# A change to a kernel

A Trainium2 kernel in raw Bass. Each change is traced through the code before it is run; then its result is given, and at the end why.

## The inputs

From the reference program:

~~~python
D_MODEL = 2048
BATCH = 1
SEQ = 256
DEPTH = 1
MIX_WIDTH = D_MODEL
GROUP_WIDTH = MIX_WIDTH // 4
HEAD_DIM = 128
N_HEADS_PER_MIXER = GROUP_WIDTH // HEAD_DIM
CHUNK = 128
SHORT_CONV = 3
CONFORMER_CONV = 31
POOL_WINDOWS = (2, 4, 8, 16)
POOL_GROUP = GROUP_WIDTH // len(POOL_WINDOWS)
D_FF = ((8 * D_MODEL // 3 + 255) // 256) * 256
PLE_DIM = 256
EPS = 1e-6
A_COLS = 2 * GROUP_WIDTH
B_COLS = 3 * GROUP_WIDTH
C_COLS = 2 * GROUP_WIDTH
D_COLS = GROUP_WIDTH
IN_COLS = A_COLS + B_COLS + C_COLS + D_COLS
N_MIXERS = 4
N_SWA = (DEPTH + 3) // N_MIXERS
N_RWKV = (DEPTH + 2) // N_MIXERS
N_MLSTM = (DEPTH + 1) // N_MIXERS
N_FOX = DEPTH // N_MIXERS
SWA_HEAD_DIM = 64
SWA_HEADS = D_MODEL // SWA_HEAD_DIM
SWA_KV_HEADS = SWA_HEADS // 8
SWA_GROUP = SWA_HEADS // SWA_KV_HEADS
SWA_WIDTH = SWA_HEADS * SWA_HEAD_DIM
SWA_KV_WIDTH = SWA_KV_HEADS * SWA_HEAD_DIM
SWA_IN = 2 * SWA_WIDTH + 2 * SWA_KV_WIDTH
SWA_WINDOW = 128
SWA_BLOCK = 128
REL_BUCKETS = 32
RWKV_N_MIX = 6
def setup_inputs(seed=0):
    out = dict(first_inputs(seed))
    for name, value in second_inputs(seed + 1).items():
        if name != "x":
            out[name + "_2"] = value
    return out
def setup_inputs(seed=0):
    import zlib
    import numpy as np
    out = dict(_drawn_inputs(seed))
    spreads = {}
    factors = {'sgu_ln_g': 5.931,
     'sgu_ln_b': 8.0,
     'sgu_b': 4.144,
     'cf_conv_b': 4.358,
     'cf_ln_g': 3.477,
     'cf_ln_b': 8.0,
     'norm_ple_g': 7.846,
     'rel_bias_2': 2.821,
     'swa_norm_2': 4.48,
     'swa_q_gain_2': 8.0,
     'swa_k_gain_2': 8.0,
     'swa_sinks_2': 32.509}
    for name, (base, spread) in spreads.items():
        noise = np.random.default_rng([zlib.crc32(name.encode()), seed]).standard_normal(out[name].shape)
        drawn = base * np.exp(spread * noise) if base else spread * noise
        out[name] = __import__('jax').numpy.asarray(drawn.astype(out[name].dtype))
    for name, factor in factors.items():
        out[name] = (out[name] * factor).astype(out[name].dtype)
    return out
~~~

## The kernel

This version passes the check below. Parts that the changes do not touch are left out, as marked.

~~~python
import numpy as np
from contextlib import ExitStack
import concourse.bass as bass
import concourse.mybir as mybir
F32 = mybir.dt.float32
F32R = mybir.dt.float32r
ALU = mybir.AluOpType
ACT = mybir.ActivationFunctionType
AX = mybir.AxisListType.X
P = 128
D = 2048
S = 256
# ... lines 13 to 29 left out
UNITS = [(8, e) for e in "adadaaaa"]
# ... lines 31 to 41 left out
PLE_UNIT = len(UNITS)
# ... lines 43 to 47 left out
START = [sum(n for n, _ in UNITS[:u]) for u in range(len(UNITS) + 1)]
# ... lines 49 to 54 left out
class Block:
# ... lines 56 to 61 left out
    def split(self, *p):
        return self.v0 + self.plan.index(p)
# ... lines 64 to 67 left out
def quad(kind, q):
    return [(kind, q)]
# ... lines 70 to 79 left out
PAIR_AT = {0: dict(add=1, m1=12, mix=19, gate=20, silu=21, **SUMS),
           1: dict(hidden=1, turn=2, m1=12, mix=19, gate=20, low=21, silu=21, put=9, fetch=12, **SUMS),
           2: dict(hidden=1, sums=4, turn=5, m1=12, mix=19, gate=20, low=21, silu=21, put=10, fetch=13, **SUMS),
           3: dict(hidden=1, turn=2, m1=12, sums_high=17, mix=19, gate=20, sums_low=21, low=21, silu=21, put=9, fetch=12,
                   **SUMS)}
DOWN_AT = [dict(hidden=1, turn=3, low=13, m1=14, mix=15, mixed_gate=16, bank=18, mixed_up=19, put=9, fetch=11),
# ... lines 86 to 92 left out
SO_AT = [dict(scale=2, turn=4, gated=12, high=14, low=14, m1=13, mix=17, mixed_gate=18, mixed_up=19, bank=19, put=10, fetch=10),
# ... lines 94 to 100 left out
def split_order():
    order, s = [], 0
    starts = {b.raw: b for b in BLOCKS}
    while s < CHUNKS:
# ... lines 105 to 110 left out
        for p in b.plan:
            if p[0] == "n":
                order.append(("n", s + b.loads.index(p), None))
            else:
                order.append((p[0], s + b.loads.index(("g", p[1])), s + b.loads.index(("u", p[1]))))
        s += len(b.loads)
    return order
SPLITS = split_order()
# ... lines 119 to 130 left out
for _block in BLOCKS:
    if "summed" in _block.at:
        BY_DMA += [(_block.raw + _block.loads.index(("g", _q)), _block.raw + _block.loads.index(("u", _q))) for _q in _block.quads]
# ... lines 134 to 136 left out
for _block in BLOCKS:
    for _q, _i in _block.at.get("summed", {}).items():
        SUMMED_AT[_block.v0 + _i] = (_block.raw + _block.loads.index(("g", _q)), _block.raw + _block.loads.index(("u", _q)))
# ... lines 140 to 156 left out
LAST_CHUNK[PLE_UNIT] = OWN[START[PLE_UNIT] + 13] + 1
# ... lines 158 to 160 left out
HALVES = "d" + "fx" + "xx" * 3 + "d" + "dx" + "aa" + "xx" + "dd" + "aa" + "xx"
H_MIX, H_X, H_VEC, H_INIT, H_PZ, H_PO, H_CB, H_CN, H_OA = 0, 1, 9, 10, 12, 14, 16, 18, 20
M_HC, M_SC, M_BG = range(3)
H_SWA = len(HALVES)
HALVES += "xx"
H_Q, H_PV = {}, {}
for _v in range(2, 9):
    if _v >= 5:
        H_PV[_v - 5, 2] = len(HALVES); HALVES += "a"
    if 4 <= _v <= 7:
        H_PV[_v - 4, 0] = len(HALVES); HALVES += "a"
    if _v <= 5:
        H_Q[_v - 2] = len(HALVES); HALVES += "aa"
    if 4 <= _v <= 7:
        H_PV[_v - 4, 1] = len(HALVES); HALVES += "a"
T_FFN, T_HID, T_PLE, T_SWA, T_K, T_OG = 0, 4, 15, 19, 22, 23
def low_count(n):
    return n + 1 - (n >= T_K)
ROUNDS = ((0, 0, 8, 1), (1, 0, 4, 2), (1, 4, 4, 2))
ATT = START[SWA_UNIT]
BY_ACT = range(24, 72)
POOL_LOW = [ATT + 26 + 8 * g + i for g in range(4) for i in (0, 3, 6)]
CONV_CHUNKS = [s for s in range(26, 60) if s not in (42, 56, 57)]
BY_PRODUCT = (27, 29, 31, 33, 35, 36, 38, 40, 44, 46, 48, 49, 51, 53, 54, 58)
def bucket_rows():
    n = np.arange(3 * P)
    dist = n - (P - 1)
    valid = (dist >= 0) & (dist < P)
    dd = np.where(valid, dist, 0)
    exact = 16
    large = exact + (np.log(np.maximum(dd, 1).astype(np.float32) / exact) / np.log(P / exact)
                     * (32 - exact)).astype(np.int32)
    bucket = np.where(dd < exact, dd, np.minimum(large, 31))
    rows = np.zeros((33, 3 * P), np.float32)
    rows[bucket[valid], n[valid]] = 1.0
    rows[32, ~valid] = MASKED
    return rows
def pool_counts():
    return np.array([[min(t + 1, w) for w in WINDOWS for t in range(16)]], np.float32)
def build(nc, x, p, norm_mix_g, w_in, sgu_ln_g, sgu_ln_b, sgu_w, sgu_b, sc_conv_w, cf_conv_w,
          cf_conv_b, cf_ln_g, cf_ln_b, pool_w, pool_scale, w_out, norm_ffn_g, w_gate, w_up, w_down,
          norm_ple_g, w_ple_gate, w_ple_proj, final_norm_g, rel_bias, swa_norm, swa_w_in,
          swa_q_gain, swa_k_gain, swa_sinks, swa_w_out, buckets, counts, out, bias_rows):
    def rows(w):
        return w.rearrange("l (k p) n -> p (l k) n", p=P)
    win_v, wout_v, wg_v, wu_v, wd_v = map(rows, (w_in, w_out, w_gate, w_up, w_down))
    wpg_v, wpp_v, swi_v, swo_v = map(rows, (w_ple_gate, w_ple_proj, swa_w_in, swa_w_out))
# ... lines 208 to 213 stand in the diff
    with ExitStack() as ctx:
        def sb(name, shape, dt=F32):
            return ctx.enter_context(nc.sbuf_tensor(name, shape, dt))
        def bank(name):
            return ctx.enter_context(nc.psum_tensor(name, [P, 512], F32))
        def sem(name):
            return ctx.enter_context(nc.semaphore(name))
        w_raw = sb("w_raw", [P, RAW, CK, CW])
        w_hi = sb("w_hi", [P, SPL, CK, CW], F32R)
        w_lo = sb("w_lo", [P, SPL, CK, CW], F32R)
        with ExitStack() as first:
            yh, yl = (first.enter_context(nc.sbuf_tensor(n, [P, KT, S], F32R)) for n in ("yh", "yl"))
        with ExitStack() as second:
            third_bias = second.enter_context(nc.sbuf_tensor("third_bias", [P, D], F32))
            prob = [second.enter_context(nc.sbuf_tensor(f"prob{i}", [P, 1024], F32)) for i in range(2)]
            other_bias = second.enter_context(nc.sbuf_tensor("other_bias", [P, D], F32))
            prob += [second.enter_context(nc.sbuf_tensor(f"prob{i}", [P, 1024], F32)) for i in range(2, 4)]
        oh, ol = sb("oh", [P, KT, S], F32R), sb("ol", [P, KT, S], F32R)
        hh, hl = sb("hh", [P, KT, S], F32R), sb("hl", [P, KT, S], F32R)
        resid = sb("resid", [P, T, D])
        wide = sb("wide", [P, T, D])
        gates = sb("gates", [P, 4, CW])
        tile = [gates[:].rearrange("p i n -> p (i n)")[:, 1024 * i:1024 * (i + 1)] for i in range(2)]
        tile += [sb(f"tile{i}", [P, 1024]) for i in range(2, 4)]
        with ExitStack() as first:
            y_sums_hi, y_sums_lo = (first.enter_context(nc.sbuf_tensor(n, [P, TRIPLES, 4, P], F32R))
                                    for n in ("y_sums_hi", "y_sums_lo"))
            h_sums_hi, h_sums_lo = (first.enter_context(nc.sbuf_tensor(n, [P, PAIRS_OF_DOWN, 4, P], F32R))
                                    for n in ("h_sums_hi", "h_sums_lo"))
            h_wide = first.enter_context(nc.sbuf_tensor("h_wide", [P, PAIRS_OF_DOWN, 4, P], F32))
        tile += [sb(f"tile{i}", [P, 1024]) for i in range(4, 8)]
        big = sb("big", [P, D])
        def tok(i):
            return tile[i][:].rearrange("p (t n) -> p t n", t=T)
        def feat(i):
            return tile[i][:].rearrange("p (k n) -> p k n", k=4)
        ident = sb("ident", [P, P])
        vec = sb("vec", [P, 114])
        cw = sb("cw", [P, TAPS * 4])
        gfs = sb("gfs", [P, KT])
        gqk = sb("gqk", [P, 1])
        sinks = sb("sinks", [P, 32])
        neg_sinks = sb("neg_sinks", [P, 32])
        rcount = sb("rcount", [P, 4, 16])
        first16 = sb("first16", [P, 4, 16])
        minus_half = sb("minus_half", [P, 16])
# ... lines 260 to 288 left out
        raw_in = [sem(f"raw_in{i}") for i in range(RAW)]
        hi_ready = sem("hi_ready")
        lo_ready = sem("lo_ready")
        used = sem("used")
        left = {"a": sem("left_act"), "d": sem("left_dve")}
        tp_ready = sem("tp_ready")
        tp_left = {"a": sem("tp_left_act"), "d": sem("tp_left_dve")}
        feat_hi = sem("feat_hi")
        x0_high = sem("x0_high")
        w0_half = sem("w0_half")
        consts = sem("consts")
        masked = sem("masked")
        prod = sem("prod")
        squares = sem("squares")
        want = sem("want")
        eps_done = sem("eps_done")
        got = sem("got")
        vstep = sem("vstep")
        conv = sem("conv")
        lag_product = sem("lag_product")
        mix_blocks = sem("mix_blocks")
        mix_out = sem("mix_out")
        mixed_in = sem("mixed_in")
        mix_copied = sem("mix_copied")
        gated_conv = sem("gated_conv")
        mix_hi = sem("mix_hi")
        mix_ready = sem("mix_ready")
        bias_psum = sem("bias_psum")
        bias_sb = sem("bias_sb")
        sgu_ready = sem("sgu_ready")
        sgu_sum = sem("sgu_sum")
        oa_ready = sem("oa_ready")
        pooled = sem("pooled")
        x1_ready = sem("x1_ready")
        q_squares = sem("q_squares")
        scores = sem("scores")
        scored = sem("scored")
        smax = sem("smax")
        expd = sem("expd")
        gate_scaled = sem("gate_scaled")
        og_ready = sem("og_ready")
        last_bank = sem("last_bank")
        last_sums = sem("last_sums")
        blocks_done = sem("blocks_done")
        turned = sem("turned")
        low_by_pool = sem("low_by_pool")
        p_blocks = sem("p_blocks")
# ... lines 336 to 341 stand in the diff
        y_sums = sem("y_sums")
        y_sums_high = sem("y_sums_high")
        y_sums_low = sem("y_sums_low")
        w_sums = sem("w_sums")
        proj_out = sem("proj_out")
        proj_in = sem("proj_in")
        tops_copied = sem("tops_copied")
        tops_added = [sem(f"tops_added{i}") for i in range(2)]
        m1_copied = sem("m1_copied")
        mixed_up = sem("mixed_up")
        gate_sum = sem("gate_sum")
        silu_done = sem("silu_done")
        up_sum = sem("up_sum")
        h_sums = sem("h_sums")
        h_sums_high = sem("h_sums_high")
        h_sums_low = sem("h_sums_low")
        mixed_added = sem("mixed_added")
        def wait_left(eng, u):
            e = UNITS[u][1]
            n = sum(1 for _, o in UNITS[:u + 1] if o == e)
            eng.wait_ge(left[e], n)
        def wait_unit(eng, u):
            eng.wait_ge(used, LAST_CHUNK[u])
        def wait_low(eng, v):
            s = SPLITS[v][1]
            if s in POOL_LOW:
                eng.wait_ge(low_by_pool, POOL_LOW.index(s) + 1)
            else:
                eng.wait_ge(lo_ready, v + 1 - sum(1 for i in POOL_LOW if OWN[i] < v))
        def wait_raw_read(eng, s):
            wait_low(eng, LAST_READ[s])
            if s in LAST_SUM:
                eng.wait_ge(w_sums, LAST_SUM[s])
        def taker(h):
            return "a" if HALVES[h] == "a" else "d"
        def wait_half_left(eng, h):
            n = sum(1 for i in range(h + 1) if taker(i) == taker(h))
            eng.wait_ge(tp_left[taker(h)], n)
        def wait_half(eng, h):
            eng.wait_ge(tp_ready, h + 1)
        def hi_count(h):
            return sum(1 for i in range(h + 1) if HALVES[i] == "x")
        def bank_of(h):
            return (sp if h in (H_X + 2, H_X + 3, H_X + 6, H_X + 7) else tp)[h % 2]
        def before(h):
            if h in (H_MIX, H_X, H_X + 2, H_X + 3):
                return None
# ... lines 389 to 408 left out
            (big[:, 512:1024], sgu_ln_b.rearrange("l h d -> l (h d)").partition_broadcast(P)),
            (sinks[:], swa_sinks.partition_broadcast(P)),
            (first16[:].rearrange("p g t -> p (g t)"), counts.partition_broadcast(P)),
        ]
        def turn_buffers(n):
            if n < T_PLE:
                return tile[2][:], tile[3][:]
            if n < T_K:
                i = 2 * ((n - T_PLE) % 2)
                return tile[2 + i][:], tile[3 + i][:]
            if n == T_K:
                return wide[:, 0, 1024:], wide[:, 0, 1024:]
            i = (n - T_OG) % 2
            return tile[(5, 3)[i]][:], tile[(5, 3)[i]][:]
        def bias_of(g):
            return (big, other_bias, third_bias)[g % 3][:].rearrange("p (h n) -> p h n", h=HG)
        out_t = wide[:].rearrange("p t n -> p (t n)").rearrange("p (k n) -> p k n", k=KT)
        def turned_tile(n):
            return turn_buffers(n)[1].rearrange("p (q k t n) -> p k t q n", q=4, k=4, t=T)
        mixed = [wide[:, 0, 1024 * i:1024 * (i + 1)] for i in range(2)]
        lag_tile = [wide[:, 1, 1024 * i:1024 * (i + 1)].rearrange("p (k n) -> p k n", k=4) for i in range(2)]
        def mixed_tile(i):
            return mixed[i % 2].rearrange("p (q k t n) -> p k t q n", q=4, k=4, t=T)
        def quarters(dst):
            return dst.rearrange("p k (t q n) -> p k t q n", t=T, q=4)
        def conv_operands(lag, f):
            col = 4 * (TAPS - 1 - lag) + f
            return feat(0)[:, f, 0:S - lag], cw[:, col:col + 1], vec[:, V_CB + f:V_CB + f + 1]
        def weight_sums(a, b):
            i = BY_DMA.index((a, b))
            return wide[:, i % 2].rearrange("p (i n) -> p i n", i=4)
        def sums_of(v):
            kind, a, b = SPLITS[v]
            if (a, b) in BY_DMA:
                return weight_sums(a, b)[:, 2:4] if kind == "t" else weight_sums(a, b)[:, 0:2]
            return w_raw[:, (b if kind == "t" else a) % RAW]
        block = ctx.enter_context(nc.Block())
        @block.sync
        def _(sp_):
            def load(s, view, k, col):
                if s >= RAW:
                    wait_raw_read(sp_, s - RAW)
                sp_.dma_start(w_raw[:, s % RAW], view[:, bass.ds(k, CK), bass.ds(col, CW)]).then_inc(
                    raw_in[s % RAW], 16)
            def move(n, freed=None):
                if freed is not None:
                    sp_.wait_ge(turned, 64 * n)
# ... lines 456 to 471 stand in the diff
            def fetch_mixed(i):
                sp_.wait_ge(mix_out, 16 * (i + 1))
                from_quarters(mixed[i % 2], parked_m[i], mixed_in)
            def put_probs(n):
                sp_.wait_ge(p_blocks, n + 1)
                sp_.dma_start(parked_p[n % 4][:, :], prob[n % 4][:]).then_inc(p_out[n % 4], 16)
            def fetch_probs(n):
                sp_.wait_ge(p_out[n % 4], 16 * (n // 4 + 1))
                from_quarters(prob[n % 4], parked_p[n % 4], p_in[n % 4])
            for c in range(8):
                cols = slice(S * c, S * (c + 1))
                sp_.dma_start(resid[:, :, cols], x_v[:, :, cols]).then_inc(x_in[c], 16)
                load(c, win_v, CK * c, CW * IN_ORDER[0])
            for dst, src in small_loads:
                sp_.dma_start(dst, src).then_inc(params_in, 16)
            for u in range(1, 8):
                for c in range(8):
                    load(START[u] + c, win_v, CK * c, CW * IN_ORDER[u])
                    if 8 * u + c in (28, 44, 52):
                        put_mixed((28, 44, 52).index(8 * u + c))
                    if 8 * u + c in (30, 46, 54):
                        fetch_mixed((30, 46, 54).index(8 * u + c))
            for j in range(NG):
                load(START[PROJ_UNIT + j], wpp_v, 0, CW * j)
            for j in range(NG):
                for c in range(8):
                    load(START[OUT_UNIT + j] + c, wout_v, OUT_ROWS[c], CW * j)
                    if j >= 2 and c == 4:
                        move(T_FFN + j - 2)
            def proj(j):
                return wide[:, :, CW * j:CW * (j + 1)], parked_w[j].rearrange("p (t n) -> p t n", t=T)
            def put_proj(j):
                wait_left(sp_, PROJ_UNIT + j)
                sp_.dma_start(proj(j)[1], proj(j)[0]).then_inc(proj_out, 16)
            def fetch_proj(j):
                wait_low(sp_, SPLITS.index(("s",) + BY_DMA[-1]))
                sp_.dma_start(proj(j)[0], proj(j)[1]).then_inc(proj_in, 16)
            def load_block(b, of_role, row, col_of_role, n=None):
                for i, p in enumerate(b.loads):
                    role = int(p[0] == "u" or p[:2] == ("n", 1))
                    load(b.raw + i, of_role[role], row + CK * p[-1], col_of_role[role])
                    if i == b.at.get("put"):
                        put(n)
                    if i == b.at.get("fetch"):
                        fetch(n)
            for n, (i, c) in enumerate(WOVEN):
                load(START[FFN_UNIT] + n, (wg_v, wu_v)[i], CK * c, 0)
                if n in (4, 12):
                    move(T_FFN + 2 + n // 8)
                if n in (1, 6, 9, 14):
                    put_proj((1, 6, 9, 14).index(n))
            for m in range(1, 4):
                load_block(PAIR[m], (wg_v, wu_v), 0, (CW * m, CW * m), T_HID + m - 1)
            for r in range(2):
                for e in range(2):
                    load_block(DOWNS[r][e], (wd_v, wd_v), r * KT, (CW * 2 * e, CW * (2 * e + 1)), T_HID + 4 * r + 3)
                for m in range(4 * r + 4, min(4 * r + 8, PAIRS)):
                    load_block(PAIR[m], (wg_v, wu_v), 0, (CW * m, CW * m), T_HID + m - 1)
            for n, (d, c) in enumerate(TAIL):
                load(START[DOWN_UNIT[2]] + n, wd_v, 2 * KT + CK * c, CW * d)
                if n == 12:
                    move(T_HID + PAIRS - 1)
# ... lines 534 to 548 stand in the diff
                    move(T_SWA + 1, freed=T_PLE + 3)
            for s in range(BY_ACT[0]):
                v, c = divmod(s, 8)
                load(ATT + s, swi_v, CK * c, CW * SWA_ORDER[v])
                if s == 4:
                    move(T_SWA + 2, freed=T_SWA)
            put(T_K)
            fetch(T_K)
            for n in range(9):
                put_probs(n)
                fetch_probs(n)
            put_probs(9)
            put(T_OG)
            fetch_probs(9)
            fetch(T_OG)
            put_probs(10)
            fetch_probs(10)
            put_probs(11)
            put(T_OG + 1)
            fetch_probs(11)
            fetch(T_OG + 1)
            for e, b in enumerate(OUT_PAIRS):
                for i, p in enumerate(b.loads):
                    role = int(p[0] == "u" or p[:2] == ("n", 1))
                    load(b.raw + i, swo_v, CK * p[-1], CW * (2 * e + role))
                    if e == 0 and i == 5:
                        put(T_OG + 2)
                    if e == 0 and i == 6:
                        fetch(T_OG + 2)
                    if i == b.at.get("put"):
                        put(T_OG + 3)
                    if i == b.at.get("fetch"):
                        fetch(T_OG + 3)
            for j in range(NG - 1):
                wait_left(sp_, SO_UNIT + j)
                sp_.dma_start(out_v[:, :, CW * j:CW * (j + 1)], resid[:, :, CW * j:CW * (j + 1)]).then_inc(stored, 16)
            for t in range(T):
                sp_.wait_ge(last_sums, t + 1)
                sp_.dma_start(out_v[:, t, 3 * CW:], resid[:, t, 3 * CW:]).then_inc(stored, 16)
            sp_.wait_ge(stored, 16 * (NG - 1 + T))
        @block.gpsimd
        def _(pool):
            pool.memset(ident[:], 0.0).then_inc(consts, 1)
            pool.memset(minus_half[:], -0.5).then_inc(consts, 1)
            pool.wait_ge(consts, 2)
            pool.affine_select(out=ident[:], in_=ident[:], compare_op=ALU.not_equal, fill=1.0, base=0,
                               pattern=[[-1, P]], channel_multiplier=1).then_inc(consts, 1)
# ... lines 596 to 636 left out
            wait_left(pool, PLE_UNIT + 3)
# ... lines 638 to 655 left out
        def _(act):
# ... lines 657 to 663 left out
            def split_high(v):
                kind, a, b = SPLITS[v]
                s = b if kind in "ut" else a
                if kind in "ngu":
                    act.wait_ge(raw_in[s % RAW], 16 * (s // RAW + 1))
                if kind == "t":
                    act.wait_ge(w_sums, W_SUMS[a, b] - 1)
                if kind == "s":
# ... lines 672 to 674 left out
                if kind == "u":
                    act.activation(w_hi[:, v % SPL, 1], w_raw[:, s % RAW, 1], ACT.Copy).then_inc(hi_ready, 1)
                else:
                    src = sums_of(v) if kind in "ts" else w_raw[:, s % RAW]
                    act.activation(w_hi[:, v % SPL], src, ACT.Copy).then_inc(hi_ready, 1)
            def copy_tops(b, q):
                g, u = b.raw + b.loads.index(("g", q)), b.raw + b.loads.index(("u", q))
                i = BY_DMA.index((g, u))
# ... lines 683 to 686 left out
                if i >= 2:
                    wait_low(act, SPLITS.index(("s",) + BY_DMA[i - 2]))
# ... lines 689 to 706 left out
            def turned_high(n, dst, gains=None):
                act.wait_ge(turned, 64 * (n + 1))
# ... lines 709 to 717 left out
            def ple_turned_high(j):
                turned_high(T_PLE + j, yh[:, 4 * j:4 * j + 4], vec[:, V_PLE + 4 * j:V_PLE + 4 * j + 4])
            def swa_turned_high(j):
                turned_high(T_SWA + j, hh[:, 4 * j:4 * j + 4], gfs[:, 4 * j:4 * j + 4])
            def keys():
                act.wait_ge(turned, 64 * (T_K + 1))
# ... lines 724 to 736 left out
            def conv_product(lag):
                n = BY_PRODUCT.index(CONV_CHUNKS[lag])
                if n == 0:
                    act.wait_ge(mix_copied, M_HC + 1)
                if n >= 2:
                    act.wait_ge(conv, 4 * (CONV_CHUNKS.index(BY_PRODUCT[n - 2]) + 1))
# ... lines 743 to 756 left out
            for u in range(8):
                for c in range(8):
# ... lines 759 to 777 left out
                    if s + 1 in BY_PRODUCT:
                        conv_product(CONV_CHUNKS.index(s + 1))
# ... lines 780 to 861 left out
                act.wait_ge(gate_sum, m)
                for t in range(T):
                    last = act.activation(tok(0)[:, t], tok(0)[:, t], ACT.Silu, scale=rf[:, t:t + 1])
                last.then_inc(silu_done, 1)
            def h_sums_to_high(r):
                act.wait_ge(h_sums, 4 * r + 4)
                act.activation(h_sums_hi[:], h_wide[:], ACT.Copy).then_inc(h_sums_high, 1)
            def pair(m):
                b = PAIR[m]
                for i in range(len(b.plan)):
                    for q in b.at.get("copied", {}).get(i, ()):
                        copy_tops(b, q)
                    split_high(b.v0 + i)
                    if i == b.at.get("sums_high"):
                        h_sums_to_high(m // 4)
                    if i == b.at.get("low"):
                        hidden_high(m - 1)
                    if i == b.at["m1"]:
                        copy_m1(b)
                    if i == b.at["silu"]:
                        gate(m)
            def down(r, e):
                b = DOWNS[r][e]
                for i in range(len(b.plan)):
                    split_high(b.v0 + i)
                    if i == b.at.get("low"):
                        hidden_high(4 * r + 3)
                    if i == b.at["m1"]:
                        copy_m1(b)
            first_pair()
            for m in range(1, 4):
                pair(m)
            for r in range(2):
                for e in range(2):
                    down(r, e)
                for m in range(4 * r + 4, min(4 * r + 8, PAIRS)):
                    pair(m)
            for n in range(len(TAIL)):
                split(START[DOWN_UNIT[2]] + n)
                if n == 9:
                    hidden_high(PAIRS - 1)
                if n in (14, 16, 22):
                    d = (14, 16, 22).index(n)
                    wait_left(act, DOWN_UNIT[2] + d)
                    square(2, d)
                if n in (19, 22):
                    ple_turned_high((19, 22).index(n))
# ... lines 909 to 920 stand in the diff
                    if j == 0:
                        act.wait_ge(got, R_PLE + 1)
                    else:
                        act.wait_ge(x1_ready, j)
                    take(PLE_UNIT + j, tok(0), ACT.Sigmoid, rp)
                if n in (18, 20, 28):
                    j = (18, 20, 28).index(n)
                    act.wait_ge(x1_ready, j + 1)
                    square(3, j)
                if n in (23, 27):
                    swa_turned_high((23, 27).index(n))
            def exp(g, r):
                n = 3 * g + r
                _, h0, nh, nk = ROUNDS[r]
                act.wait_ge(smax, n + 1)
                sv = tile[(2, 6)[n % 2]][:].rearrange("p (h n) -> p h n", h=nh)
                for i in range(nh):
                    act.activation(sv[:, i], sv[:, i], ACT.Exp, bias=negm[:, n, i:i + 1],
                                   accum_out=ssum[:, n, i:i + 1])
                act.activation(ssink[:, n, 0:nh], ssink[:, n, 0:nh], ACT.Exp).then_inc(expd, 1)
            def keep_output(g, r):
                t, h0, nh, _ = ROUNDS[r]
                h = H_PV[g, r]
                wait_half(act, h)
                dst = out_t[:, 4 * g + h0 // 2:4 * g + (h0 + nh) // 2, P * t:P * (t + 1)]
                src = tp[h % 2][:, 0:HD * nh].rearrange("p (q k n) -> p k q n", q=4, n=32)
                act.activation(dst.rearrange("p k (q n) -> p k q n", q=4), src, ACT.Copy).then_inc(tp_left["a"], 1)
            def og_high(g):
                act.wait_ge(og_ready, g + 1)
                q = slice(4 * g, 4 * g + 4)
                act.activation(oh[:, q], out_t[:, q], ACT.Copy).then_inc(turned_hi, 1)
            for v in range(9):
                for c in range(8):
                    split(START[SWA_UNIT + v] + c)
                    if 8 * v + c + 6 in BY_ACT:
                        load(ATT + 8 * v + c + 6)
                    if (v, c) == (0, 2):
                        swa_turned_high(2)
                    if (v, c) == (0, 3):
                        act.wait_ge(x1_ready, 3)
                        take(PLE_UNIT + 3, tok(0), ACT.Sigmoid, rp)
                    if (v, c) == (0, 4):
                        act.wait_ge(x1_ready, 4)
                        square(3, 3)
                    if (v, c) == (0, 5):
                        high(H_SWA, hh[:, 12:16], gfs[:, 12:16])
                    if (v, c) in ((0, 7), (1, 0)):
# ... lines 968 to 1015 left out
        def _(dve):
# ... lines 1017 to 1024 left out
            def split_low(v):
                kind, a, b = SPLITS[v]
                s = b if kind in "ut" else a
                dve.wait_ge(hi_ready, v + 1)
                if kind == "u":
                    dve.tensor_tensor(w_lo[:, v % SPL, 1], w_raw[:, s % RAW, 1], w_hi[:, v % SPL, 1].bitcast(F32),
                                      ALU.subtract).then_inc(lo_ready, 1)
                else:
                    src = sums_of(v) if kind in "ts" else w_raw[:, s % RAW]
# ... lines 1034 to 1040 left out
            def sum_weights(a, b):
                g, u, n = w_raw[:, a % RAW], w_raw[:, b % RAW], W_SUMS[a, b]
                if (a, b) in BY_DMA:
                    i, into = BY_DMA.index((a, b)), weight_sums(a, b)
# ... lines 1045 to 1072 left out
            def turn(n, src):
                into = turn_buffers(n)[0].rearrange("p (r k t n) -> p k t r n", r=4, k=4, t=T)
                last = dve.transpose(into, src.rearrange("p t (k r n) -> p k t r n", k=4, r=4))
                last.then_inc(blocks_done, 1)
            def turned_low(n, dst, hi, gains=None):
# ... lines 1078 to 1086 left out
                last.then_inc(turned_lo, 1)
# ... lines 1088 to 1090 left out
            def ple_turned_low(j):
                q = slice(4 * j, 4 * j + 4)
                turned_low(T_PLE + j, yl[:, q], yh[:, q], vec[:, V_PLE + 4 * j:V_PLE + 4 * j + 4])
# ... lines 1094 to 1096 left out
            def add_resid(u, j):
                wait_unit(dve, u)
                for t in range(T):
                    cols = resid[:, t, CW * j:CW * (j + 1)]
                    last = dve.tensor_tensor(cols, acc[u % 2][t], cols, ALU.add)
                last.then_inc(left["d"], 1)
            def request(k, count):
                dve.wait_ge(squares, count)
# ... lines 1105 to 1114 left out
            def conv_steps(lag):
                if CONV_CHUNKS[lag] in BY_PRODUCT:
                    n = BY_PRODUCT.index(CONV_CHUNKS[lag])
# ... lines 1118 to 1129 left out
            for u in range(8):
                for c in range(8):
# ... lines 1132 to 1174 left out
                    if s in CONV_CHUNKS:
                        if s == CONV_CHUNKS[0]:
                            dve.wait_ge(mix_copied, M_HC + 1)
                        conv_steps(CONV_CHUNKS.index(s))
# ... lines 1179 to 1267 left out
            for j in range(NG):
                for c in range(8):
# ... lines 1270 to 1285 left out
                    if j and c == 3:
                        add_resid(OUT_UNIT + j - 1, j - 1)
# ... lines 1288 to 1322 left out
            def mix(b):
                m5, m6, m7 = tp[1][:], sp[0][:], sp[1][:]
                dve.wait_ge(used, b.v0 + max(b.plan.index(p) for p in b.plan if p[0] == "s") + 1)
# ... lines 1326 to 1352 left out
            def sum_h(r):
                if r < 2:
                    a_ = turn_buffers(T_HID + 4 * r)[1].rearrange("p (q c k t n) -> p c k t q n", q=4, c=2, k=2, t=T)
# ... lines 1356 to 1388 left out
            def first_pair():
                for c in range(16):
# ... lines 1391 to 1393 left out
                    if c == 3:
                        add_resid(OUT_UNIT + 3, 3)
# ... lines 1396 to 1402 left out
                    if c in (6, 7, 8, 10, 11):
                        sum_y((6, 7, 8, 10, 11).index(c))
# ... lines 1405 to 1434 left out
                    if i == b.at.get("hidden"):
                        hidden(4 * r + 3)
                    if i == b.at.get("add"):
                        add_bank(DOWNS[r][0], 1, n)
                    if i == b.at.get("turn"):
                        turn_hidden(4 * r + 3)
                    if i == b.at.get("low"):
                        hidden_low(4 * r + 3)
                    if i == b.at["mix"]:
                        mix(b)
                    if i == b.at["mixed_gate"]:
                        add_mixed_gate(b, 2 * e)
                    if i == b.at["mixed_up"]:
                        add_mixed_up(b, 2 * e + 1)
                    if i == b.at["bank"]:
                        add_bank(b, 2 * e, n + (1 if gate_first else 2))
            first_pair()
            for m in range(1, 4):
                pair(m)
            for r in range(2):
                for e in range(2):
                    down(r, e)
                for m in range(4 * r + 4, min(4 * r + 8, PAIRS)):
                    pair(m)
            for n in range(len(TAIL)):
                split(START[DOWN_UNIT[2]] + n)
                if n == 3:
                    hidden(PAIRS - 1)
                if n == 4:
                    turn_hidden(PAIRS - 1)
                if n == 9:
                    hidden_low(PAIRS - 1)
                if n in (13, 15, 21):
                    d = (13, 15, 21).index(n)
                    add_resid(DOWN_UNIT[2] + d, d)
                if n in (14, 16, 22):
                    d = (14, 16, 22).index(n)
                    wait_left(dve, DOWN_UNIT[2] + d)
                    turn(T_PLE + d, resid[:, :, CW * d:CW * (d + 1)])
                if n in (19, 22):
                    ple_turned_low((19, 22).index(n))
            def add_gated(j):
                wait_left(dve, PLE_UNIT + j)
                if j == 0:
                    dve.wait_ge(proj_in, 16 * NG)
                step(dve.tensor_tensor(tok(0), tok(0), wide[:, :, CW * j:CW * (j + 1)], ALU.mult))
                cols = resid[:, :, CW * j:CW * (j + 1)]
# ... lines 1482 to 1496 stand in the diff
                if n in (18, 20, 28):
                    j = (18, 20, 28).index(n)
                    dve.wait_ge(x1_ready, j + 1)
                    turn(T_SWA + j, resid[:, :, CW * j:CW * (j + 1)])
                if n in (23, 27):
                    swa_turned_low((23, 27).index(n))
            def query_stats(g):
                dve.wait_ge(q_squares, g + 1)
                dve.tensor_reduce(ms[:, R_Q + g, :], tile[5][:].rearrange("p (h n) -> p h n", n=HD), AX,
                                  ALU.add).then_inc(want, 1)
            def turn_probs(g, r):
                n = 3 * g + r
                dve.wait_ge(expd, n + 1)
                if n >= 4:
                    wait_half(dve, H_PV[divmod(n - 4, 3)])
                dve.transpose(prob[n % 4][:].rearrange("p (r b n) -> p b r n", r=4, n=32),
                              tile[(2, 6)[n % 2]][:].rearrange("p (b r n) -> p b r n", r=4, n=32)).then_inc(p_blocks, 1)
            def softmax_max(g, r):
                n = 3 * g + r
                t, h0, nh, nk = ROUNDS[r]
                dve.wait_ge(scores, n + 1)
                if r == 0:
                    dve.wait_ge(got, R_Q + g + 1)
                    dve.wait_ge(bias_tile[g % 3], 16 * (g // 3 + 1))
                if n >= 2:
                    dve.wait_ge(p_blocks, n - 1)
                w = P * nk
                sv = tile[(2, 6)[n % 2]][:].rearrange("p (h n) -> p h n", h=nh)
                bias = bias_of(g)
                for i in range(nh):
                    src = sp[i % 2][:, w * (i // 2):w * (i // 2) + w]
                    h = h0 + i
                    last = dve.scalar_tensor_tensor(sv[:, i], src, rs[:, R_Q + g, 8 * t + h:8 * t + h + 1],
                                                    bias[:, h, 0:w][:, ::-1], ALU.mult, ALU.add)
                last.then_inc(scored, 1)
                dve.wait_ge(scored, n + 1)
                step(dve.tensor_reduce(smx[:, n, 0:nh], sv, AX, ALU.max))
                of_group = slice(HG * g + h0, HG * g + h0 + nh)
                step(dve.scalar_tensor_tensor(negm[:, n, 0:nh], smx[:, n, 0:nh], -1.0, neg_sinks[:, of_group],
                                              ALU.mult, ALU.min))
                dve.tensor_tensor(ssink[:, n, 0:nh], sinks[:, of_group], negm[:, n, 0:nh], ALU.add).then_inc(smax, 1)
            def denominators(g, r):
                n = 3 * g + r
                _, h0, nh, _ = ROUNDS[r]
                den = rden[:, 3 * g + (r > 0), h0:h0 + nh]
                dve.wait_ge(expd, n + 1)
# ... lines 1543 to 1552 left out
            def gated(g):
                wait_half_left(dve, H_PV[g, 2])
                dve.wait_ge(turned, 64 * (T_OG + g + 1))
# ... lines 1556 to 1560 left out
            def og_low(g):
                dve.wait_ge(turned_hi, T_OG + g + 1)
                q = slice(4 * g, 4 * g + 4)
                dve.tensor_tensor(ol[:, q], out_t[:, q], oh[:, q].bitcast(F32), ALU.subtract).then_inc(turned_lo, 1)
# ... lines 1565 to 1665 left out
        def _(pe):
# ... lines 1667 to 1814 left out
            def first_pair():
                for c in range(16):
                    i, k = WOVEN[c]
                    if c in (0, 2, 4, 12):
                        pe.wait_ge(turned_lo, T_FFN + k // 2 + 1)
                    chunk(START[FFN_UNIT] + c, FFN_UNIT + i, k, yh, yl)
            def block(b, xh, xl, sums_hi, sums_lo, before, by_bank=None):
# ... lines 1822 to 1844 left out
                for i, p in enumerate(b.plan):
                    v = b.v0 + i
                    kind, q = p[0], p[-1]
# ... lines 1848 to 1854 left out
                    if kind == "n":
# ... lines 1856 to 1860 left out
                    if kind == "g":
                        product(m1, tokens(q, 0, 0), v, 0)
                        last = product(gate_[0], tokens(q, 1, 0), v, 1)
                    if kind == "u":
                        last = product(up[0], sums(q, 2), v, 1)
                    if kind == "t":
                        product(m7, sums(q, 1), v, 0)
                        last = product(m6, sums(q, 0), v, 1)
                    if kind == "s":
# ... lines 1870 to 1879 left out
            def down(r, e):
                b = DOWNS[r][e]
                late = min(i for i, p in enumerate(b.plan) if p[0] == "n" and p[-1] >= 6)
                def before(i, p):
                    if e == 0 and i == 0:
                        pe.wait_ge(turned_lo, T_HID + 4 * r + 3)
                    if e == 0 and i == late:
                        pe.wait_ge(turned_lo, T_HID + 4 * r + 4)
# ... lines 1888 to 1898 left out
            for n, (d, c) in enumerate(TAIL):
                if n == 0:
                    pe.wait_ge(turned_lo, T_HID + PAIRS - 1)
                if n == 8:
                    pe.wait_ge(turned_lo, T_HID + PAIRS)
                chunk(START[DOWN_UNIT[2]] + n, DOWN_UNIT[2] + d, c, hh, hl)
            for n, (j, c) in enumerate(DOWN):
                if j == 0 and c in (0, 2, 4, 6):
                    pe.wait_ge(turned_lo, T_PLE + c // 2 + 1)
                chunk(START[PLE_UNIT] + n, PLE_UNIT + j, c, yh, yl)
# ... lines 1909 to 1938 left out
            for v in range(9):
                for c in range(8):
                    u = SWA_UNIT + v
                    if v == 0 and c in (0, 2, 4):
                        pe.wait_ge(turned_lo, T_SWA + c // 2 + 1)
# ... lines 1944 to 1964 left out
            def before_out(i, p):
                if i == 0:
                    pe.wait_ge(turned_lo, low_count(T_OG + 1))
                if p == ("n", 0, 4):
                    pe.wait_ge(turned_lo, low_count(T_OG + 2))
                if p == ("n", 0, 6):
                    pe.wait_ge(turned_lo, low_count(T_OG + 3))
# ... lines 1972 to 1981 left out
def kernel(**inputs):
# ... lines 1983 to 1988 left out
    for name in _INS:
        a = _np.ascontiguousarray(inputs[name])
        arrays[f"in_{name}"] = a
        args.append(nc.dram_tensor(f"in_{name}", a.shape, _mybir.dt.from_np(a.dtype), kind="ExternalInput").ap())
    for name, a in (("buckets", bucket_rows()), ("counts", pool_counts())):
        arrays[f"const_{name}"] = a
        args.append(nc.dram_tensor(f"const_{name}", a.shape, _mybir.dt.float32, kind="ExternalInput").ap())
    out = nc.dram_tensor("out", (1, S, D), _mybir.dt.float32, kind="ExternalOutput").ap()
    bias_rows = nc.dram_tensor("bias_rows", (32, 3 * P), _mybir.dt.float32, kind="Internal").ap()
# ... lines 1998 to 2000 left out
~~~

## The check

Each version is built for the chip and then run in the instruction-level simulator with its race detector on. The run must end, and the outputs must be finite and agree with the reference within bounds. A version can fail by a data race, a semaphore race, a deadlock, NaN or inf, wrong values, a read of memory that it has not written, or a refusal by the build. The simulator fills memory that was never written with NaN and refuses most reads of bytes that still belong to an earlier tile.

## Change 1, to the kernel above

~~~diff
--- before.py
+++ after.py
@@ -208,6 +208,7 @@
     x_v = x.rearrange("b (t p) n -> p (b t) n", p=P)
     out_v = out.rearrange("b (t p) n -> p (b t) n", p=P)
     parked = nc.dram_tensor("parked", (P, 1024), F32, kind="Internal").ap()
+    parked_odd = nc.dram_tensor("parked_odd", (P, 1024), F32, kind="Internal").ap()
     parked_w = [nc.dram_tensor(f"parked_w{i}", (P, 1024), F32, kind="Internal").ap() for i in range(NG)]
     parked_m = [nc.dram_tensor(f"parked_m{i}", (P, 1024), F32, kind="Internal").ap() for i in range(3)]
     parked_p = [nc.dram_tensor(f"parked_p{i}", (P, 1024), F32, kind="Internal").ap() for i in range(4)]
@@ -336,6 +337,7 @@
         p_out = [sem(f"p_out{i}") for i in range(4)]
         p_in = [sem(f"p_in{i}") for i in range(4)]
         blocks_out = sem("blocks_out")
+        odd_out = sem("odd_out")
         turned_hi = sem("turned_hi")
         turned_lo = sem("turned_lo")
         stored = sem("stored")
@@ -456,16 +458,22 @@
                     sp_.wait_ge(turned_lo, low_count(freed))
                 put(n)
                 fetch(n)
+            def scratch_of(n):
+                return parked_odd if n in (T_PLE + 1, T_PLE + 3) else parked
+            def out_of(n):
+                odd = (T_PLE + 1, T_PLE + 3)
+                return (odd_out, 1 + odd.index(n)) if n in odd else (blocks_out, n + 1 - sum(n > o for o in odd))
             def put(n):
                 sp_.wait_ge(blocks_done, n + 1)
-                sp_.dma_start(parked[:, :], turn_buffers(n)[0]).then_inc(blocks_out, 16)
+                sp_.dma_start(scratch_of(n)[:, :], turn_buffers(n)[0]).then_inc(out_of(n)[0], 16)
             def from_quarters(dst, scratch, landed):
                 blocks = scratch.rearrange("(q j) (r m) -> r j q m", q=4, r=4)
                 for r in range(4):
                     sp_.dma_start(dst[32 * r:32 * (r + 1)].rearrange("p (q m) -> p q m", q=4), blocks[r]).then_inc(landed, 16)
             def fetch(n):
-                sp_.wait_ge(blocks_out, 16 * (n + 1))
-                from_quarters(turn_buffers(n)[1], parked, turned)
+                landed, count = out_of(n)
+                sp_.wait_ge(landed, 16 * count)
+                from_quarters(turn_buffers(n)[1], scratch_of(n), turned)
             def put_mixed(i):
                 sp_.wait_ge(mix_blocks, i + 1)
                 sp_.dma_start(parked_m[i][:, :], mixed[i % 2]).then_inc(mix_out, 16)
@@ -534,15 +542,28 @@
                 if n in (3, 6, 9, 16):
                     fetch_proj((3, 6, 9, 16).index(n))
                 if n == 22:
-                    move(T_PLE)
+                    put(T_PLE)
+            def fetch_into_freed(n, freed):
+                sp_.wait_ge(turned, 64 * n)
+                sp_.wait_ge(turned_lo, low_count(freed))
+                fetch(n)
             for n, (j, c) in enumerate(DOWN):
                 load(START[PLE_UNIT] + n, wpg_v, CK * c, CW * j)
                 if n == 0:
-                    move(T_PLE + 1, freed=T_PLE - 1)
+                    put(T_PLE + 1)
+                    fetch(T_PLE)
+                if n == 3:
+                    fetch_into_freed(T_PLE + 1, T_PLE - 1)
                 if n == 6:
-                    move(T_PLE + 2, freed=T_PLE)
+                    sp_.wait_ge(turned, 64 * (T_PLE + 1))
+                    put(T_PLE + 2)
+                if n == 8:
+                    fetch_into_freed(T_PLE + 2, T_PLE)
                 if n == 12:
-                    move(T_PLE + 3, freed=T_PLE + 1)
+                    sp_.wait_ge(turned, 64 * (T_PLE + 2))
+                    put(T_PLE + 3)
+                if n == 15:
+                    fetch_into_freed(T_PLE + 3, T_PLE + 1)
                 if n == 26:
                     move(T_SWA, freed=T_PLE + 2)
                 if n == 28:
@@ -909,12 +930,12 @@
             rp = rs[:, R_PLE]
             for n in range(len(DOWN)):
                 split(START[PLE_UNIT] + n)
-                if n == 3:
+                if n == 4:
                     ple_turned_high(2)
-                if n == 4:
+                if n == 5:
                     wait_left(act, PLE_UNIT - 1)
                     square(2, 3)
-                if n == 9:
+                if n == 11:
                     ple_turned_high(3)
                 if n in (17, 19, 27):
                     j = (17, 19, 27).index(n)
@@ -1482,15 +1503,15 @@
                 dve.tensor_tensor(cols, cols, tok(0), ALU.add).then_inc(x1_ready, 1)
             for n in range(len(DOWN)):
                 split(START[PLE_UNIT] + n)
-                if n == 3:
+                if n == 4:
+                    add_resid(PLE_UNIT - 1, 3)
                     ple_turned_low(2)
-                    add_resid(PLE_UNIT - 1, 3)
-                if n == 4:
+                if n == 5:
                     wait_left(dve, PLE_UNIT - 1)
                     turn(T_PLE + 3, resid[:, :, 3 * CW:])
-                if n == 5:
+                if n == 6:
                     request(R_PLE, 24)
-                if n == 9:
+                if n == 11:
                     ple_turned_low(3)
                 if n in (17, 19, 27):
                     add_gated((17, 19, 27).index(n))
~~~

### Trace

1. The hunks, in order.
 - Hunk 1 adds DRAM scratch `parked_odd` (P,1024).
 - Hunk 2 adds semaphore `odd_out`.
 - Hunk 3 adds `scratch_of` and `out_of`. Turns 16 and 18 (T_PLE=15) use `parked_odd`/`odd_out`. Every other turn uses `parked`/`blocks_out`, with the count n + 1 less the number of odd turns before it.
 - Hunk 4 (sync) splits the moves of turns 15 to 18 into `put` at TAIL n=22 and DOWN n=0, 6, 12, and `fetch` at DOWN n=0, 3, 8, 15.
 - Hunk 5 (ACT) moves high(2) from n=3 to 4, `square(2, 3)` from 4 to 5, and high(3) from 9 to 11.
 - Hunk 6 (DVE) moves `add_resid` and low(2) from n=3 to 4 and swaps them; turn(18) moves to n=5, `request` to 6, low(3) to 11.

2. Are the counts right? `blocks_out` gives n=14: 15, n=15: 16, n=17: 18-1=17, n=19: 20-2=18, n=22: 23-2=21. These are consecutive over the non-odd turns. `odd_out` gives 1 for turn 16 and 2 for turn 18. Each `put` adds one full 16. The Trainium skill (DMA page) warns that two DMAs in flight on one semaphore can fill each other's count. For `blocks_out`, put(17) stands after fetch(15), which waited for 16*16. For `odd_out`, put(18) stands after fetch(16), which waited for 16*1. Neither semaphore has two puts in flight. The printed code has no other wait on `blocks_out`.

3. Does `turned` mix two fetches? Each fetch adds 4*16=64. fetch(15) is the first of the group. fetch(16) waits `turned, 64 * 16`, fetch(17) waits 64*17, fetch(18) waits 64*18, and `move(19)` waits 64*19. Fetches 15 to 19 therefore never overlap. For fetch(14) against fetch(15): put(15) needs `blocks_done` 16, which turn(15) posts on DVE at TAIL n=14. That is after `hidden_low(PAIRS - 1)` at n=9, which follows turn 14's landing through the high half. So 64*15 is complete before 15 starts.

4. Scratch reuse in DRAM. `parked` is written by put(15), read by fetch(15), and next written by put(17), after `sp_.wait_ge(turned, 64 * (T_PLE + 1))`. The value is 64*16, not 64*17: all four DMAs of fetch(15) have landed, so its reads are over. put(18) waits 64*17, the landing of fetch(16), before rewriting `parked_odd`. put(19), inside `move`, waits 64*19, which covers fetch(17). Correct in all three places.

5. SBUF buffers by `turn_buffers`: 15 and 17 use tiles 2 (blocks) and 3 (landing); 16 and 18 use tiles 4 and 5; 19 returns to 2 and 3.
 - turn(17) writes tile 2 at DVE TAIL n=22. put(15) must have read it. DVE n=19 runs `ple_turned_low(0)`, whose high half waits `turned, 64 * 16`, which implies put(15) ended.
 - turn(18) writes tile 4 at DOWN n=5. low(1) at TAIL n=22 follows landing 16, hence put(16) ended.
 - turn(19) at n=18 follows low(2) at n=4; turn(20) at n=20 follows low(3) at n=11.
 - Landing tiles: fetch(17) into tile 3 waits `turned_lo` 16, so low(0) has read it. fetch(18) into tile 5 waits 17, so low(1) has read it. fetch(16) keeps its old waits, 64*16 and `turned_lo` 15.
 The body of `turned_low` is left out in part; the matching `og_low` waits on `turned_hi`, and `low` subtracts `hi`, so the chain through high is what its arguments need.

6. The early put(16) has lost the waits on `turned` and `turned_lo`. It reads tile 4, protected by `sp_.wait_ge(blocks_done, n + 1)` = 17, and writes `parked_odd` for the first time. Neither lost wait guarded anything put(16) still touches. fetch(16) retains both.

7. Can the later fetches deadlock against the raw ring? The tail has 44-32=12 k-tiles, 6 chunks for each of 4 column groups, 24 in all. Load START[PLE]+k waits the low split of TAIL 24+k-RAW. RAW is left out. The passing ACT loop issues `load(ATT + 8 * v + c + 6)` right after its split of 8*v+c; a ring under 6 would, if that load waits like the sync one, make ACT wait for a chunk it has not split. So RAW is taken as at least 6.
 - ACT and DVE stop at TAIL n=19 for fetch(15). It stands after load DOWN 0 (low of TAIL 18, done) and put(16) (turn(16), done by DVE at TAIL 16). It proceeds.
 - They stop at TAIL n=22 for fetch(16), after load DOWN 3: low of TAIL 21, done.
 - They stop at DOWN n=4 for fetch(17), after load DOWN 8: low of DOWN 2, done. put(17) needs `blocks_done` 18, posted by turn(17), which stands before low(1) in the same DVE trip: `turn` precedes `ple_turned_low` at n=22.
 - They stop at DOWN n=11 for fetch(18), after load DOWN 15: low of DOWN 9, done. put(18) needs turn(18) at DVE n=5, done.
 Even RAW=5 would pass these four points.

8. Does moving `add_resid` to n=4 starve PE? PE needs that bank for unit PLE_UNIT+1, the same `u % 2`. The DOWN order is left out; `LAST_CHUNK[PLE_UNIT]` at START+13 says unit 0 ends at n=13, with six chunks of others before it. If PE stalls for the bank at n=4, ACT and DVE still split chunk 4 with chunks 0 to 3 used. `add_resid` waits only for PE's earlier unit, and now stands ahead of low(2), so the DMA wait no longer holds the bank back.

9. Other cross-engine order. ACT n=5 `wait_left(act, PLE_UNIT - 1)` is met by DVE n=4. turn(18) at n=5 follows that same increment. `request(R_PLE, 24)` at DVE n=6 needs the ACT squares at n=5, and ACT reaches them without DVE n=6. ACT's `got` wait lies at n=17. low(3) at n=11 serves PE's c=6 wait for `turned_lo` 19. PE stalled there leaves chunk 11 splittable if c=6 stands near n=12; the slot count is left out, but unit 0's final chunk at 13 puts c=6 at most a few chunks earlier unless others fall between.

10. The riskiest access is put(17) rewriting `parked` while fetch(16) may still be in flight. Fetch(16) reads `parked_odd`, and the wait for 64*16 closes fetch(15). No printed line leaves a race, a miscount or a cycle. The residual doubt is an unprinted wait on `blocks_out` with the old count, or the unprinted ring sizes. The forecast is a pass.

Verdict before the run: it passes the check (chance of passing: 87 in 100).

### Result

The version passed the check. It also gave the right result on a Trainium2 chip.

## Why change 1 passed

A near version failed with a semaphore race:

~~~text
SemaphoreRace: SP (I-1004) waits for semaphore $180 blocks_out >= 256, which can be met by SP (I-996) (incremented it to 256) and also by SP (I-1002) (incremented it to 272): on hardware the wait may pass after either.
~~~

From that version to this one:

~~~diff
--- before.py
+++ after.py
@@ -338,4 +338,5 @@
         p_in = [sem(f"p_in{i}") for i in range(4)]
         blocks_out = sem("blocks_out")
+        odd_out = sem("odd_out")
         turned_hi = sem("turned_hi")
         turned_lo = sem("turned_lo")
@@ -460,7 +461,10 @@
             def scratch_of(n):
                 return parked_odd if n in (T_PLE + 1, T_PLE + 3) else parked
+            def out_of(n):
+                odd = (T_PLE + 1, T_PLE + 3)
+                return (odd_out, 1 + odd.index(n)) if n in odd else (blocks_out, n + 1 - sum(n > o for o in odd))
             def put(n):
                 sp_.wait_ge(blocks_done, n + 1)
-                sp_.dma_start(scratch_of(n)[:, :], turn_buffers(n)[0]).then_inc(blocks_out, 16)
+                sp_.dma_start(scratch_of(n)[:, :], turn_buffers(n)[0]).then_inc(out_of(n)[0], 16)
             def from_quarters(dst, scratch, landed):
                 blocks = scratch.rearrange("(q j) (r m) -> r j q m", q=4, r=4)
@@ -468,5 +472,6 @@
                     sp_.dma_start(dst[32 * r:32 * (r + 1)].rearrange("p (q m) -> p q m", q=4), blocks[r]).then_inc(landed, 16)
             def fetch(n):
-                sp_.wait_ge(blocks_out, 16 * (n + 1))
+                landed, count = out_of(n)
+                sp_.wait_ge(landed, 16 * count)
                 from_quarters(turn_buffers(n)[1], scratch_of(n), turned)
             def put_mixed(i):
~~~

The easiest place to break is the first early put. SP now issues `put(T_PLE)`, then `put(T_PLE + 1)`, and only then `fetch(T_PLE)`, so two DMAs can be in flight when the fetch waits.

The near version counted both on `blocks_out`. Its fetch waited for 16*(15+1) = 256. The message says that I-996 took the semaphore to 256 and I-1002 to 272, so the wait could be met by either; in that version put(n) took the semaphore to 16*(n+1), so these are put(15) and put(16). The Trainium skill's DMA page gives the chip side: engines finish independently, so a later DMA's increments can fill an earlier one's count, and each in-flight slot needs its own semaphore.

The line that keeps this right is `return (odd_out, 1 + odd.index(n)) if n in odd else (blocks_out, n + 1 - sum(n > o for o in odd))`. put(16) now raises `odd_out`, so only put(15) can bring `blocks_out` to 256. The next increment of `blocks_out`, put(17), stands on SP after fetch(15)'s wait. put(18), the next on `odd_out`, stands after fetch(16)'s wait for 16.

The data are separated too: `scratch_of` sends turn 16 to `parked_odd`, and put(17) rewrites `parked` only after `sp_.wait_ge(turned, 64 * (T_PLE + 1))`, when fetch(15) has landed.

The trace in hindsight. The forecast was right. Step 2 decided it: one put in flight per semaphore, with the counts 16, 1, 17, 2 for turns 15 to 18, which recount correctly.

Step 10 ranks "put(17) rewriting `parked` while fetch(16) may still be in flight" as the riskiest access and rightly clears it itself: fetch(16) reads `parked_odd`, so the two share no scratch. The risk the near run shows is put(16) issued before fetch(15)'s wait.

Step 3's close on turn 14 rests on the left-out bodies of `hidden_high` and `hidden_low`; step 5 partly on that of `turned_low`; steps 7 to 9 on an inferred RAW, left-out slot counts and a left-out DOWN order. The pass settles those doubts for the simulator, and the chip run gave the right result.

To carry over. When a DMA is issued ahead of the wait on an earlier DMA, check that the two do not raise the same semaphore, unless the wait takes the total of both (as with the four DMAs of one fetch on `turned`) or the later one is ordered after the earlier one's increments, and recount every later threshold after splitting it.
